# A change to a kernel

A Trainium2 kernel in raw Bass. Each change is traced through the code before it is run; then its result is given, and at the end why.

## The inputs

From the reference program:

~~~python
D_MODEL = 1024
BATCH = 1
SEQ = 256
DEPTH = 2
N_A_LAYERS = DEPTH // 2
N_B_LAYERS = DEPTH - N_A_LAYERS
M_HEADS = 4
M_DV = D_MODEL // M_HEADS
M_DK = M_DV // 2
M_CHUNK = 64
GATE_CAP = 15.0
M_QK_W = M_HEADS * M_DK
M_V_W = M_HEADS * M_DV
M_IN_COLS = 2 * M_QK_W + 2 * M_V_W + 2 * M_HEADS
M_SPLITS = [M_QK_W, 2 * M_QK_W, 2 * M_QK_W + M_V_W, 2 * M_QK_W + 2 * M_V_W, 2 * M_QK_W + 2 * M_V_W + M_HEADS]
A_HEAD_DIM = 64
A_Q_HEADS = D_MODEL // A_HEAD_DIM
A_KV_HEADS = 4
A_GROUP = A_Q_HEADS // A_KV_HEADS
WINDOW = 128
ROPE_DIM = A_HEAD_DIM // 4
ROPE_THETA = 500000.0
D_FF = 4 * D_MODEL
PLE_DIM = 256
LN_EPS = 1e-5
DEEPNORM_ALPHA = (2 * DEPTH) ** 0.25
DEEPNORM_BETA = (8 * DEPTH) ** -0.25
DEPTH_2 = 1
HEAD_DIM = 64
N_HEADS_NSA = 8
N_KV_NSA = 2
GROUP_NSA = N_HEADS_NSA // N_KV_NSA
N_HEADS_FOX = 8
MIX_WIDTH = (N_HEADS_NSA + N_HEADS_FOX) * HEAD_DIM
NSA_Q_W = N_HEADS_NSA * HEAD_DIM
NSA_KV_W = N_KV_NSA * HEAD_DIM
FOX_W = N_HEADS_FOX * HEAD_DIM
D_PLE = 256
def setup_inputs(seed=0):
    out = dict(first_inputs(seed))
    for name, value in second_inputs(seed + 1).items():
        if name != "x":
            out[name + "_2"] = value
    return out
def setup_inputs(seed=0):
    import zlib
    import numpy as np
    out = dict(_drawn_inputs(seed))
    spreads = {}
    factors = {'a_b_igate': 58.458,
     'a_head_norm_g': 8.0,
     'kv_b': 4.555,
     'b_b_q': 8.0,
     'b_sinks': 8.0,
     'ple_b_gate': 8.0,
     'ffn1_norm_2': 2.808,
     'q_norm_nsa_2': 4.938,
     'k_norm_cmp_2': 30.547,
     'k_norm_slc_2': 8.0,
     'k_norm_win_2': 8.0,
     'cmp_pos_k_2': 8.0,
     'cmp_pos_v_2': 25.809,
     'q_norm_fox_2': 4.44,
     'k_norm_fox_2': 3.766,
     'ffn2_norm_2': 4.224,
     'ple_gate_norm_2': 28.662,
     'ple_norm_2': 12.147,
     'out_norm_nsa_2': 3.624,
     'out_norm_fox_2': 3.8}
    for name, (base, spread) in spreads.items():
        noise = np.random.default_rng([zlib.crc32(name.encode()), seed]).standard_normal(out[name].shape)
        drawn = base * np.exp(spread * noise) if base else spread * noise
        out[name] = jnp.asarray(drawn.astype(out[name].dtype))
    for name, factor in factors.items():
        out[name] = (out[name] * factor).astype(out[name].dtype)
    return out
~~~

## The kernel

This version passes the check below. Parts that the changes do not touch are left out, as marked.

~~~python
import math
from contextlib import ExitStack
import numpy as np
import concourse.bass as bass
from concourse import mybir
F32 = mybir.dt.float32
F32R = mybir.dt.float32r
BF16 = mybir.dt.bfloat16
I32 = mybir.dt.int32
ALU = mybir.AluOpType
ACT = mybir.ActivationFunctionType
AX = mybir.AxisListType
P = 128
# ... lines 14 to 17 left out
BANK = 512
# ... lines 19 to 34 left out
N_CMP = (SEQ - CMP_BLOCK) // CMP_STRIDE + 1
# ... lines 36 to 39 left out
class Signal:
    def __init__(self, sem):
        self.sem, self.total = sem, 0
class Chain:
    def __init__(self, eng, steps):
        self.eng, self.steps = eng, steps
# ... lines 46 to 70 left out
def plan_weights(a):
# ... lines 72 to 75 left out
    def cols(w, n0, n1):
# ... lines 77 to 86 left out
    def mlp(up, down, hid, width):
# ... lines 88 to 90 left out
        def piece_down(c):
            cols(down[c * width:(c + 1) * width, :], 0, D)
# ... lines 93 to 99 left out
    def ple(gate, proj):
        cols(proj, 0, D)
        early.append(len(loads))
        for c in range(2):
            cols(gate, c * BANK, (c + 1) * BANK)
# ... lines 105 to 121 left out
    cols(a["b_w_q"][0], 512, 1024)
# ... lines 123 to 129 left out
    cols(a["w_in_2"][0], 512, 1024)
    cols(a["w_in_2"][0], 0, 512)
# ... lines 132 to 140 left out
    for n0 in (1816, 2328):
        cols(a["w_in_2"][0], n0, n0 + BANK)
# ... lines 143 to 147 left out
    slot_of, after, last, usual = [], [], None, []
# ... lines 149 to 161 left out
def parts_of(K, n):
    if K.slot_of[n] is None:
# ... lines 164 to 172 left out
    out, at = [], 0
# ... lines 174 to 197 left out
def split_high(K, act, n):
    if n < len(K.loads):
        act.wait_ge(K.slot_loaded[n % SLOTS], 16 * sum(len(K.loads[m]) for m in range(n % SLOTS, n + 1, SLOTS)))
        if K.part_after[n] is not None:
# ... lines 202 to 215 left out
def split_half_high(K, act, n, j):
    if n < len(K.loads) and half_of(load_size(K, n), j):
# ... lines 218 to 220 left out
        elif n == 0 or lo == 0:
            act.wait_ge(K.slot_loaded[n % SLOTS], 16 * sum(len(K.loads[m]) for m in range(n % SLOTS, n + 1, SLOTS)))
            if K.part_after[n] is not None:
# ... lines 224 to 235 left out
def weights_here(K, pe, n, half=1):
# ... lines 237 to 247 left out
    return K.nc.tensor.matmul(out, x[1], w[0], start=False, stop=stop)
# ... lines 249 to 275 left out
def up_rows(K, pe, c, q, first):
    nc = K.nc
    for half in range(2):
        w = [joined(x, KT // 2, BANK) for x in parts_of(K, first + half)]
        tiles = [(k, half * KT // 2 + k, j) for k in range(KT // 2) for j in range(2)]
        cols = lambda j: slice((2 * q + j) * P, (2 * q + j + 1) * P)
        for k, kk, j in tiles:
            if k % 2 == 0 and j == 0:
                weights_here(K, pe, first + half, k // 2)
            nc.tensor.matmul(K.psum[:, rows_bank(q, j), :].rearrange("p (a n) -> p a n", a=2), w[0][:, k, cols(j)],
                             K.xT_both[:, :, kk, :], start=kk == 0, stop=False)
        for k, kk, j in tiles:
            mm = nc.tensor.matmul(K.psum[:, rows_bank(q, j), 0:SEQ], w[1][:, k, cols(j)], K.xT[0][:, kk, :],
# ... lines 289 to 291 left out
        elif half == 1:
            mm.then_inc(K.filled.sem, 1)
def gated_bank(q, g):
    return 6 - 2 * q + g
def gated_rows(K, pe, q, first):
    nc = K.nc
    cols = slice(q * P, (q + 1) * P)
    for half in range(2):
# ... lines 300 to 302 left out
        for k, kk, g in tiles:
            nc.tensor.matmul(K.psum[:, gated_bank(q, g), :].rearrange("p (a n) -> p a n", a=2), w[0][:, k, g, cols],
                             K.xT_both[:, :, kk, :], start=kk == 0, stop=False)
        for k, kk, g in tiles:
            mm = nc.tensor.matmul(K.psum[:, gated_bank(q, g), 0:SEQ], w[1][:, k, g, cols], K.xT[0][:, kk, :],
# ... lines 308 to 310 left out
        elif half == 1:
            mm.then_inc(K.filled.sem, 1)
def feed_forward(K, count, width, gated, tail, embedding=False, rows={}):
# ... lines 314 to 321 left out
    fill0, act0, hid0 = K.filled.total, K.act_took.total, K.hidden_ready.total
# ... lines 323 to 338 left out
    K.filled.total += count
# ... lines 340 to 345 left out
    emb_load, emb_fill0, emb_took0 = K.next_load, K.filled.total, K.act_took.total
    if embedding:
        K.filled.total += 2 * TT - 1
# ... lines 349 to 371 left out
    def up_ready(eng, c, t):
        if t == 0:
            eng.wait_ge(K.filled.sem, fill0 + c + 1)
# ... lines 375 to 414 left out
    def _(pe):
        def up(c, t):
# ... lines 417 to 435 left out
            for half in range(2):
# ... lines 437 to 440 left out
                elif half == 1:
                    mm.then_inc(K.filled.sem, 1)
# ... lines 443 to 481 left out
        def embedding_piece(t, h):
# ... lines 483 to 491 left out
            mm.then_inc(K.load_used if i == 2 * TT - 1 else K.filled.sem, 1)
# ... lines 493 to 531 left out
    def _(act):
# ... lines 533 to 582 left out
        def own(step, *args):
            if step == "copy":
# ... lines 585 to 588 left out
                else:
                    act.wait_ge(K.filled.sem, emb_fill0 + i + 1)
# ... lines 591 to 594 left out
    def _(dve):
        for step, *args in steps():
            if step == "split":
                split_ahead(K, dve, "dve", *args)
            elif step == "hidden":
# ... lines 600 to 609 left out
                if gated and c >= 1:
                    both = hid[:, c % 2, t, 0:BANK]
                    if c >= 3:
                        dve.wait_ge(K.rows_high.sem, rhigh0 + TT * (c - 3) + t + 1)
                    nc.vector.tensor_tensor(both.rearrange("p (g n) -> p g n", g=2), gated_rows_halves(t)[0],
# ... lines 615 to 619 left out
                    nc.vector.tensor_tensor(both[:, 0:SEQ], both[:, 0:SEQ], row[:, :],
# ... lines 621 to 662 left out
class Tail:
    def __init__(self, K, kind, ready, order, gain=None, shift=None, step=None, column=None, lead=None, ready_x=False,
                 by_rstd=False):
        self.by_rstd = by_rstd
        self.ready_x, self.order = ready_x, order
        self.K, self.kind, self.ready, self.lead = K, kind, ready, lead
        self.gain, self.shift, self.step, self.column = gain, shift, step, column
        self.scaled = column is not None
        self.marks, self.row_loads = {}, list(K.row_loads)
        self.region, K.region = K.region, None
        self.stat0, self.rstd0 = K.stat_ready.total, K.rstd_ready.total
        self.rows0, self.square0 = K.rows_ready.total, K.square_ready.total
        self.turned0, self.high0, self.low0 = K.turned.total, K.high_turned.total, K.low_turned.total
        self.lead_load = K.next_load
        if kind == "layer":
            K.stat_ready.total += TT
            K.rows_ready.total += 2 * TT
        if kind == "root":
            K.rows_ready.total += 2 * TT if step is not None else 0
            K.square_ready.total += 2 * TT
        if kind != "plain":
            K.rstd_ready.total += TT
        K.turned.total += 2 * TT
        K.high_turned.total += 2 * TT
        K.low_turned.total += 2 * TT
        K.led = lead is not None
    def rows(self, eng, t, h):
        if self.kind == "layer" or self.step is not None:
# ... lines 691 to 699 left out
        K, nc = self.K, self.K.nc
# ... lines 701 to 766 left out
        K, nc = self.K, self.K.nc
# ... lines 768 to 788 left out
    def pe(self, pe, own=None):
        K, nc = self.K, self.K.nc
        for step, *args in self.order[0]():
# ... lines 792 to 801 left out
            elif step == "lead":
# ... lines 803 to 808 left out
                if half == 1:
                    mm.then_inc(K.filled.sem, 1)
# ... lines 811 to 813 left out
        K, nc = self.K, self.K.nc
# ... lines 815 to 833 left out
        at = first - h * KT // 2
        return self.K.psum[:, 4 + 2 * t + h, at * P:(at + n) * P].rearrange("p (k n) -> p k n", k=n)
    def scale(self, first):
        return self.K.cols[:, self.column + first:self.column + first + 1] if self.scaled else 1.0
# ... lines 838 to 1244 left out
def rotate_both(K, ch, x, table=1, done=None):
    nc = K.nc
    n = x.shape[2]
    at = table * TT * HALF
# ... lines 1249 to 1258 left out
    if done is None:
        ch.do(last)
    else:
        last.then_inc(done.sem, 1)
def taken_in(K, c, t):
    return {0: [(K.uqa[:, t, 512:640], 0, 128), (K.uqa[:, t, 768:896], 128, 256), (K.uqa[:, t, 640:768], 256, 384),
                (K.uv2[:, t, VSL:VWN], 384, 512)],
            1: [(K.uqa[:, t, 0:512], 0, 512)],
            2: [(K.uqa[:, t, 896:1024], 0, 128), (K.uv2[:, t, VWN:VF], 128, 280), (K.uv2[:, t, FL:VW], 280, 288)],
            3: [(K.uqf[:, t, 0:512], 0, 512)],
# ... lines 1269 to 1275 stand in the diff
        self.sc0, self.ms0, self.pr0 = K.scores_ready.total, K.masked_scores.total, K.probs_ready.total
        self.kp0, self.tu0 = K.probs_kept.total, K.probs_turned.total
# ... lines 1278 to 1284 stand in the diff
        K.mask_written.total += sum(self.filled)
        for signal in (K.scores_ready, K.masked_scores, K.probs_ready, K.probs_turned, K.values_ready):
            signal.total += self.n
        K.probs_kept.total += self.kept(self.n)
        K.act_turned.total += sum(by_act)
        K.dve_turned.total += self.n - sum(by_act)
        K.group_out.total += len(groups)
    def kept(self, i):
        return sum(1 for u in self.units[:i] if u["keep"] is not None)
    def tiles(self, u):
        return [(s, min(P, u["size"] - s)) for s in range(0, u["size"], P)]
    def copied(self, eng, i):
        if self.by_act[i]:
            eng.wait_ge(self.K.act_turned.sem, self.ac0 + sum(self.by_act[:i + 1]))
# ... lines 1299 to 1305 stand in the diff
        for pair in range(4):
            u = self.units[i + pair]
            nc.tensor.matmul(K.psum[:, self.banks[i], pair * n:(pair + 1) * n], u["q"], u["k"], start=pair == 0,
                             stop=False, skip_group_check=True)
        mask = self.units[i]["mask"][1].unsqueeze(1).broadcast_to([P, N_Q, N_CMP])
        nc.tensor.matmul(K.psum[:, self.banks[i], 0:4 * n], K.ident16[:, :], mask, start=False, stop=True,
                         skip_group_check=True).then_inc(K.scores_ready.sem, 4)
    def joint_maximum(self, dve, ch, i):
        K, nc, n = self.K, self.K.nc, 8 * N_CMP
        by_head = lambda x: x.rearrange("p (h n) -> p h n", n=N_CMP)
        dve.wait_ge(K.scores_ready.sem, self.sc0 + i + 4)
        scores, top = by_head(K.psum[:, self.banks[i], 0:n]), K.neg_max[:, 2 * i:2 * i + 8]
        ch.do(nc.vector.tensor_reduce(top, scores, AX.X, ALU.max, negate=True))
        dve.wait_ge(K.probs_turned.sem, self.tu0 + i)
        nc.vector.tensor_tensor(by_head(K.cmp_probs[:, :]), scores, top.unsqueeze(2).broadcast_to([P, 8, N_CMP]),
                                ALU.add).then_inc(K.masked_scores.sem, 4)
    def joint_keep(self, dve, ch, i):
        K, nc = self.K, self.K.nc
        probs = K.cmp_probs[:, :].rearrange("p (h n) -> p h n", n=N_CMP)
        dve.wait_ge(K.probs_ready.sem, self.pr0 + i + 4)
        ch.do(nc.vector.tensor_reduce(K.sums[:, 2 * i:2 * i + 8], probs, AX.X, ALU.add))
# ... lines 1327 to 1333 stand in the diff
        for n, u in enumerate(two):
            if self.filled[i + n]:
                pe.wait_ge(K.mask_written.sem, self.mw0 + sum(self.filled[:i + n + 1]))
            elif self.prior[i + n] is not None:
                pe.wait_ge(K.probs_ready.sem, self.pr0 + self.prior[i + n] + 1)
# ... lines 1339 to 1345 stand in the diff
        for n, u in enumerate(two):
            if self.filled[i + n]:
                continue
            out = self.pair(i + n)
            if u["size"] == P and u["fill"] is not None:
                whole = K.psum[:, self.banks[i + n], :].rearrange("p (a n) -> p a n", a=2)
                nc.tensor.matmul(whole[:, :, P:SEQ], K.ident16[:, :],
                                 K.window16[:, 0:P].unsqueeze(1).broadcast_to([P, 2, P]), start=False, stop=False,
                                 skip_group_check=True)
            if u["bias"] is not None:
# ... lines 1356 to 1359 left out
            nc.tensor.matmul(out[:, :, lo:lo + w], K.ident16[:, :], mask.unsqueeze(1).broadcast_to([P, 2, w]),
                             start=False, stop=True, skip_group_check=True).then_inc(K.scores_ready.sem, 1)
    def turn(self, pe, i):
        K, nc, u = self.K, self.K.nc, self.units[i]
        if u["joint"]:
            pe.wait_ge(K.probs_kept.sem, self.kp0 + self.kept(i) + 4)
            self.copied(pe, i - 1)
            nc.tensor.transpose(K.psum[0:8 * N_CMP, self.turn_bank, 0:P], K.cmp_probs[:, :],
# ... lines 1368 to 1370 left out
        if u["keep"] is not None:
# ... lines 1372 to 1374 left out
        for a in range(2):
            for j, (s, w) in enumerate(self.tiles(u)):
                tr = nc.tensor.transpose(K.psum[0:w, self.turn_bank, (2 * a + j) * P:(2 * a + j + 1) * P],
                                         self.probs[:, i % 3, a, s:s + w], K.ident[:, :])
        tr.then_inc(K.probs_turned.sem, 1)
    def values(self, pe, i):
        K, nc, u = self.K, self.K.nc, self.units[i]
        if u["joint"]:
            self.copied(pe, i + 3)
            pe.wait_ge(K.group_out.sem, self.og0 + i // 4)
            nc.tensor.matmul(K.psum[:, self.value_bank, :], self.probsT[i % self.depth][0:8 * N_CMP, 0:P],
# ... lines 1386 to 1391 left out
        for n in (i, i + 1):
            u = self.units[n]
            for a in range(2):
                at = u["cols"][a] % 8 * HD
                for j in range(len(tiles)):
                    for q in range(0, P, 32):
                        col = (2 * a + j) * P + q
                        mm = nc.tensor.matmul(K.psum[q:q + 32, self.value_bank, at:at + HD],
                                              self.probsT[n % self.depth][:, col:col + 32], u["v"][a][j], start=(j == 0),
                                              stop=(j == len(tiles) - 1))
        mm.then_inc(K.values_ready.sem, 2)
    def turned_values(self, pe, i, taken):
        K, nc, two = self.K, self.K.nc, self.units[i:i + 2]
# ... lines 1405 to 1407 left out
        tiles, t = self.tiles(two[0]), i // 2 % 2
        out = K.psum[:, self.value_bank, :].rearrange("p (a q) -> p a q", a=2)[:, :, t * P:(t + 1) * P]
        for j in range(len(tiles)):
            for n, u in enumerate(two):
                probs = self.probsT[(i + n) % self.depth].rearrange("p (a j q) -> p a j q", a=2, j=2)
                mm = nc.tensor.matmul(out[n * HD:(n + 1) * HD, :, :], u["v"][0][j], probs[:, :, j, :],
                                      start=t == 0, stop=j == len(tiles) - 1, skip_group_check=True)
        mm.then_inc(K.values_ready.sem, 2)
    def copy(self, eng, i):
        K, nc, u = self.K, self.K.nc, self.units[i]
# ... lines 1418 to 1420 left out
        if u["joint"]:
            nc.scalar.activation(self.probsT[i % self.depth][0:8 * N_CMP, 0:P], K.psum[0:8 * N_CMP, self.turn_bank, 0:P],
                                 ACT.Copy).then_inc(K.act_turned.sem, 4)
            return
        w = min(P, u["size"])
        if u["size"] > P:
            src, dst = K.psum[:, self.turn_bank, :], self.probsT[i % self.depth]
        else:
            src, dst = [z.rearrange("p (a j q) -> p a j q", a=2, j=2)[:, :, 0, :]
                        for z in (K.psum[0:w, self.turn_bank, :], self.probsT[i % self.depth][0:w, :])]
        if self.by_act[i]:
            nc.scalar.activation(dst, src, ACT.Copy).then_inc(K.act_turned.sem, 1)
        else:
            nc.vector.tensor_copy(dst, src).then_inc(K.dve_turned.sem, 1)
    def exponentials(self, act, i):
        K, nc, u = self.K, self.K.nc, self.units[i]
        if u["joint"]:
# ... lines 1438 to 1444 stand in the diff
            e = nc.scalar.activation(self.probs[:, i % 3, a, 0:u["size"]], self.pair(i)[:, a, :], ACT.Exp,
                                     bias=K.neg_max[:, u["cols"][a]:u["cols"][a] + 1],
                                     accum_out=K.sums[:, u["cols"][a]:u["cols"][a] + 1])
        e.then_inc(K.probs_ready.sem, 1)
    def fill(self, act, i):
        K, nc, u = self.K, self.K.nc, self.units[i]
        act.wait_ge(K.probs_ready.sem, self.pr0 + self.prior[i] + 1)
        nc.scalar.activation(self.pair(i), u["fill"].unsqueeze(1).broadcast_to([P, 2, u["size"]]),
                             ACT.Copy).then_inc(K.mask_written.sem, 1)
    def maximum(self, dve, ch, i):
# ... lines 1455 to 1460 stand in the diff
        top = K.neg_max[:, first:second + 1:second - first]
        m = nc.vector.tensor_reduce(top, self.pair(i), AX.X, ALU.max, negate=True)
        if u["sink"] is not None:
            ch.do(m)
            h = u["sink"]
            m = nc.vector.tensor_tensor(top, top, K.neg_sinks[:, h:h + 3:2], ALU.min)
        m.then_inc(K.masked_scores.sem, 1)
    def sink_logit(self, dve, p):
        K, nc = self.K, self.K.nc
        dve.wait_ge(K.masked_scores.sem, self.ms0 + 2 * p + 2)
        g = p // 2
        nc.vector.tensor_tensor(K.sink_share[:, 4 * p:4 * p + 4], K.neg_max[:, 4 * p:4 * p + 4],
                                K.neg_sinks[:, 4 * g:4 * g + 4], ALU.subtract).then_inc(K.sink_logits.sem, 1)
    def sink_exponential(self, act, p):
        K, nc = self.K, self.K.nc
# ... lines 1476 to 1478 left out
    def scale(self, dve, ch, p):
        K, nc = self.K, self.K.nc
# ... lines 1481 to 1485 left out
        for i in (2 * p, 2 * p + 1):
            u = self.units[i]
            for a, col in enumerate(u["cols"]):
                probs = self.probs[:, i % 3, a, 0:u["size"]]
                m = nc.vector.tensor_scalar(probs, probs, K.sums[:, col:col + 1], None, ALU.mult)
            m.then_inc(K.probs_kept.sem, 1)
    def keep(self, dve, ch, i):
        if self.units[i]["joint"]:
            self.joint_keep(dve, ch, i)
    def shares_of(self, dve, ch, g):
        K, nc = self.K, self.K.nc
        dve.wait_ge(K.probs_ready.sem, self.pr0 + 4 * g + 4)
        if self.units[4 * g]["joint"]:
# ... lines 1499 to 1501 left out
        if self.groups[g]["gate"] is not None:
            ch.do(nc.vector.tensor_tensor(K.recip[:, :], K.recip[:, :], self.groups[g]["gate"], ALU.mult))
    def group(self, dve, ch, g):
        K, nc = self.K, self.K.nc
        dve.wait_ge(K.values_ready.sem, self.va0 + 4 * g + 4)
        out = K.psum[:, self.value_bank, :].rearrange("p (h d) -> p h d", d=HD)
        z = self.groups[g]["z"]
        r = K.recip[:, :].unsqueeze(2).broadcast_to([P, 8, HD])
        z = z.rearrange("p (h d) -> p h d", d=HD)
        if not self.groups[g]["add"]:
            nc.vector.tensor_tensor(z, out, r, ALU.mult).then_inc(K.group_out.sem, 1)
            dve.wait_ge(K.group_out.sem, self.og0 + g + 1)
        else:
# ... lines 1515 to 1518 left out
            dve.wait_ge(K.z_added.sem, self.za0 + sum(x["add"] for x in self.groups[:g + 1]))
class Input:
    def __init__(self, K, src, buf):
        self.K, self.src, self.buf = K, src, buf
        self.turned0, self.high0, self.low0 = K.input_turned.total, K.input_high.total, K.input_low.total
        for signal in (K.input_turned, K.input_high, K.input_low):
            signal.total += PLE // P
        K.p_loads += 1
        self.loads = K.p_loads
    def sp(self, sp):
        K = self.K
        sp.dma_start(self.buf[:, :, :], self.src.rearrange("(t p) d -> p t d", p=P)).then_inc(K.p_loaded, 16)
    def pe(self, pe):
        K, nc = self.K, self.K.nc
# ... lines 1533 to 1541 left out
        K, nc = self.K, self.K.nc
# ... lines 1543 to 1546 left out
        K, nc = self.K, self.K.nc
# ... lines 1548 to 1551 left out
class OutProduct:
    def __init__(self, K, first, stat=None):
        self.K, self.first, self.sums0 = K, first, K.sums_ready.total
        self.stat = stat or stationary(K.xT)
        K.sums_ready.total += 3
# ... lines 1557 to 1562 left out
        K, n = self.K, self.first + load
# ... lines 1564 to 1575 left out
        K, n = self.K, self.first + load
# ... lines 1577 to 1589 left out
        K, n = self.K, self.first + load
# ... lines 1591 to 1602 left out
def sink_mixer(K, a, tail):
# ... lines 1604 to 1606 left out
    led, K.led = K.led, False
# ... lines 1608 to 1613 left out
    filled0, took0 = K.filled.total, K.dve_took.total
    K.filled.total += 3
# ... lines 1616 to 1623 left out
    units = []
    for g in range(4):
        for t in range(TT):
            for half in range(2):
                size = (t + 1) * P
                rows = slice(half * HD, (half + 1) * HD)
                units.append(dict(q=[K.attT1[rows, pair, t * P:(t + 1) * P] for pair in (2 * g, 2 * g + 1)],
                                  k=[K.keys1[rows, g, 0:size]] * 2, size=size, bias=None,
                                  keep=True, sink=4 * g + half, joint=False,
                                  cols=[8 * g + 4 * t + half + 2 * a for a in range(2)],
# ... lines 1634 to 1636 left out
    at = Units(K, units, [], K.probs1, K.probsT1, banks=[4 + i % 2 for i in range(16)], turn_bank=6, value_bank=7, by_act=[True] * 16)
    out = OutProduct(K, first + OUT, lambda kk, t: [x[:, kk, t * P:(t + 1) * P] for x in K.zT8])
    given = Input(K, a["p"][1, 0], K.p1)
    K.region = K.values_ready.sem, at.va0 + len(units)
# ... lines 1641 to 1875 left out
    def _(pe):
        for step, *args in pe_steps():
            if step == "dense":
# ... lines 1879 to 1906 left out
                elif k == 3 and half == 1:
                    mm.then_inc(K.filled.sem, 1)
# ... lines 1909 to 1989 left out
    def _(dve):
        ch = Chain(dve, K.dve_step)
        for step, *args in dve_steps():
            if step == "low":
                split_half_low(K, dve, first + args[0], args[1])
            elif step == "take":
# ... lines 1996 to 2000 left out
                if t == 0:
                    dve.wait_ge(K.filled.sem, filled0 + c + 1)
# ... lines 2003 to 2051 left out
def nsa_mixer(K, a, tail):
# ... lines 2053 to 2055 left out
    led, K.led = K.led, False
# ... lines 2057 to 2064 left out
    filled0, act0, dve0 = K.filled.total, K.act_took.total, K.dve_took.total
# ... lines 2066 to 2078 left out
    K.filled.total += 6
# ... lines 2080 to 2109 left out
    units, groups = [], []
    kinds = [("slc", 0), ("win", 0), ("slc", 1), ("cmp", 0), ("win", 1), ("cmp", 1), ("fox", 0), ("fox", 1)]
    for kind, t in kinds:
        q0, q1 = t * P, (t + 1) * P
        size = (t + 1) * P
        values = lambda at: [K.uv2[:, s, at:at + HD] for s in range(t + 1)]
        for n in range(4):
            kv, half = n // 2, n % 2
            pairs, rows = (2 * kv, 2 * kv + 1), slice(half * HD, (half + 1) * HD)
            two = [2 * pair + half for pair in pairs]
            u = dict(q=[K.attT2[rows, (12 if kind == "fox" else 0) + pair, q0:q1] for pair in pairs], size=size,
                     mask=(t * P, K.window16[:, P:SEQ]), bias=None, keep=None, sink=None, fill=None, joint=False,
                     cols=[2 * len(units) // 8 * 8 + h for h in two])
            if kind == "fox":
                u.update(k=[K.keysF[rows, pair, 0:size] for pair in pairs],
                         bias=[(K.sel16[:, h, :], K.fox16[:, 0:size]) for h in two],
                         v=[values(VF + h * HD) for h in two])
            elif kind == "cmp":
                u.update(q=K.attT2[:, n, q0:q1], k=K.cmp_kT[:, n // 2, :, :], size=N_CMP, keep=K.cmp_keep[:, t, :],
                         mask=(0, K.cmp_mask16[:, t, :]), joint=n == 0)
            else:
                first_key, vc = (0, VSL) if kind == "slc" else (2, VWN)
                u.update(k=[K.keys2[rows, first_key + kv, 0:size]] * 2, v=[values(vc + kv * HD)] * 2)
            units.append(u)
        z = K.z[:, t, 512:1024] if kind == "fox" else K.z[:, t, 0:512]
        gate = None
        if kind != "fox":
            which = ("cmp", "slc", "win").index(kind)
            gate = K.uv2[:, t, GA:VF].rearrange("p (h c) -> p h c", c=3)[:, :, which]
# ... lines 2139 to 2145 stand in the diff
    follow = tail(out.ready)
    heads = lambda c, h, part: (K.uqa if part < 3 else K.uqf)[:, :, c:c + h * HD].rearrange("p t (h d) -> p t h d",
                                                                                           d=HD)
    TILE_BANK = [2, 3, 6, 7, 1, 0, 1, 0]
    TILE_PART = [3, 3, 2, 4, 5, 5, 6, 6]
    TILE_ORDER = [2, 0, 1, 3, 4, 5, 6, 7]
    tile_index = TILE_ORDER.index
    z_col = K.col_of["out_nsa"]
    gains = lambda i, h: K.head_gain[:, i, :].unsqueeze(1).unsqueeze(1).broadcast_to([P, TT, h, HD])
# ... lines 2155 to 2157 left out
    def pe_steps():
# ... lines 2159 to 2170 left out
        yield "dense", 2, 0, 0, range(4)
        yield "tiles", 2
        yield "dense", 2, 1, 0, range(4)
        yield "tiles", 0
        yield "tiles", 1
        yield "cw1", 1, 0, range(4)
        yield "cw1", 1, 0, range(4, 8)
        yield "scores", 0
        yield "dense", 3, 0, 1, range(2)
# ... lines 2180 to 2186 stand in the diff
        yield "tiles", 3
        yield "turn", 2
        yield "fl",
        yield "cw1", 1, 1, range(4, 8)
        yield "scores", 4
        yield "turn", 3
        yield "dense", 3, 1, 0, range(2)
        yield "dense", 3, 1, 1, range(2)
        yield "dense", 3, 1, 1, range(2, 4)
        yield "turn", 4
# ... lines 2197 to 2203 stand in the diff
        yield "hidturn", 1
        yield "scores", 8
        yield "turn", 7
        yield "dense", 4, 0, 0, range(2)
        yield "dense", 4, 0, 1, range(2)
        yield "turn", 8
        yield "values", 4
        yield "values", 6
        yield "scores", 10
# ... lines 2213 to 2244 left out
        yield "tiles", 4
        yield "tiles", 5
        yield "values", 16
        yield "values", 18
        yield "turn", 20
        yield "tiles", 6
        yield "tiles", 7
        yield "values", 20
        yield "scores", 24
# ... lines 2254 to 2260 stand in the diff
        yield "values", 24
        yield "scores", 28
        yield "turn", 27
        yield "out", 1, 0, 1
        yield "zturn", 1, 0
        yield "values", 26
        yield "turn", 28
        yield "scores", 30
        yield "turn", 29
# ... lines 2270 to 2398 left out
    def dve_steps():
# ... lines 2400 to 2414 left out
        yield "mean", 1
        yield "take", 2, 1
        yield "rotate", 1
        yield "norm", 1
        yield "low", 9, 0
        yield "scores", 0
        yield "gain", 2
        yield "mean", 2
        yield "scores", 1
# ... lines 2424 to 2432 stand in the diff
        yield "low", 11, 1
        yield "low", 12, 1
        yield "scores", 4
        yield "low", 13, 0
# ... lines 2437 to 2444 stand in the diff
        yield "scores", 8
        yield "scores", 9
        yield "low", 13, 1
        yield "low", 14, 0
        yield "hidT", 1
        yield "scores", 10
        yield "scores", 11
        yield "group", 1
        yield "low", 14, 1
# ... lines 2454 to 2481 left out
        yield "scores", 20
        yield "low", 17, 0
        yield "keep", 20
        yield "zturn", 0, 0
        yield "group", 4
        yield "shares", 5
        yield "low", 17, 1
        yield "scores", 24
        yield "scores", 25
# ... lines 2491 to 2498 stand in the diff
        yield "scores", 28
        yield "scores", 29
        yield "low", 19, 0
        yield "group", 6
        yield "zturn", 1, 0
        yield "scores", 30
        yield "scores", 31
        yield "low", 19, 1
        yield "shares", 7
# ... lines 2508 to 2536 left out
    def _(pe):
        for step, *args in pe_steps():
            if step == "dense":
# ... lines 2540 to 2570 left out
                elif k == 3 and half == 1:
                    mm.then_inc(K.filled.sem, 1)
# ... lines 2573 to 2725 left out
    def _(act):
        for step, *args in act_steps():
            if step == "high":
                split_half_high(K, act, first + args[0], args[1])
            elif step == "take" and args[1] == 0:
                c, _ = args
                act.wait_ge(K.filled.sem, filled0 + c + 1)
# ... lines 2733 to 2805 left out
            elif step == "zturn":
# ... lines 2807 to 2810 left out
                for k in range(4):
                    kk = 4 * part + k
                    m = nc.scalar.activation(K.xT[0][:, kk, t * P:(t + 1) * P], K.psum[:, bank, k * P:(k + 1) * P],
                                             ACT.Copy, scale=K.cols[:, z_col + kk:z_col + kk + 1])
# ... lines 2815 to 2817 left out
    def _(dve):
        ch = Chain(dve, K.dve_step)
        for step, *args in dve_steps():
# ... lines 2821 to 2839 left out
            elif step == "mean":
# ... lines 2841 to 2844 left out
                ch.do(nc.vector.tensor_reduce(K.head_ms[:, :, 0, f:f + h],
                                              K.squares2[:, :, 0:h * HD].rearrange("p t (h d) -> p t h d", d=HD),
                                              AX.X, ALU.add))
# ... lines 2848 to 2872 left out
            elif step == "blocks":
# ... lines 2874 to 2876 left out
                for h in range(N_KV):
                    tok = K.kc2[:, which, h, :].rearrange("p (n s) -> p s n", s=CMP_STRIDE)
                    for half in range(2):
                        js = slice(half * JJ // 2, (half + 1) * JJ // 2)
                        m = nc.vector.tensor_tensor(
                            K.block_sum2[:, which, js, h * N_CMP:(h + 1) * N_CMP],
                            tok[:, 0:CMP_STRIDE:2, half:half + N_CMP],
                            K.cols[:, pos + half * JJ // 2:pos + (half + 1) * JJ // 2].unsqueeze(2).broadcast_to(
                                [P, JJ // 2, N_CMP]), ALU.add)
                m.then_inc(K.blocks_added.sem, 1)
            elif step == "picks":
                nc.vector.memset(K.block_sum2[:, :, :, nb:32], 0.0)
                nc.vector.tensor_reduce(K.cmp_heads[:, :], K.ident[:, 0:8 * N_CMP].rearrange(
                    "p (h n) -> p h n", n=N_CMP), AX.X, ALU.add)
                nc.vector.tensor_reduce(K.picks[:, :], K.ident[:, :].rearrange("p (c n) -> p n c", c=4), AX.X,
# ... lines 2892 to 2911 left out
            elif step == "ck":
# ... lines 2913 to 2921 left out
                ch.do(nc.vector.tensor_reduce(K.cmp_ms[:, 0:N_KV], K.cmp_sq2[:, :, :], AX.X, ALU.add))
# ... lines 2923 to 2982 left out
            elif step == "zturn":
# ... lines 2984 to 2986 left out
                for k in range(4):
                    kk = 4 * part + k
                    dst = [x[:, kk, t * P:(t + 1) * P] for x in K.xT]
                    m = nc.vector.scalar_tensor_tensor(dst[1], K.psum[:, bank, k * P:(k + 1) * P],
                                                       K.cols[:, z_col + kk:z_col + kk + 1], dst[0].bitcast(F32),
# ... lines 2992 to 3027 left out
def mlstm_mixer(K, a, tail):
# ... lines 3029 to 3039 left out
    K.col_of, n = {}, 0
    for name, vec in lists:
        K.col_of[name] = n
        n += vec.shape[0] // P
    K.n_cols = n
    K.small_loads = len(lists) + 9
# ... lines 3046 to 3051 left out
    K.region = K.values_ready.sem, H
    follow = tail(out.ready)
    bank = lambda c, t: 2 * ((c + 1) % 2) + t
# ... lines 3055 to 3057 left out
        return sum(len(mlstm_gated(K, b, s)) for b in range(c + 1) for s in range(TT) if (b, s) <= (c, t))
# ... lines 3059 to 3256 left out
    def _(sp):
# ... lines 3258 to 3280 left out
        sp.wait_ge(K.scores_ready.sem, H)
# ... lines 3282 to 3285 left out
    def _(pe):
# ... lines 3287 to 3289 left out
        for step, *args in pe_steps():
            if step == "dense":
# ... lines 3292 to 3301 left out
                if c == 0 and t == 0:
# ... lines 3303 to 3314 left out
                    if half == 1:
                        mm.then_inc(K.filled.sem, 1)
                    continue
                for k in ks:
# ... lines 3319 to 3321 left out
                    if c == 1:
                        for j in range(2):
                            cols = slice((2 * t + j) * P, (2 * t + j + 1) * P)
                            mm = product(K, K.psum[:, bank(c, t), j * SEQ:(j + 1) * SEQ],
                                         [w[0][:, k, cols], w[1][:, k, cols]], [x[:, kk, :] for x in K.xT],
# ... lines 3327 to 3332 left out
                elif k == 3 and half == 1:
                    mm.then_inc(K.filled.sem, 1)
# ... lines 3335 to 3381 left out
            elif step == "scores":
# ... lines 3383 to 3403 left out
                mm.then_inc(K.scores_ready.sem, 1)
# ... lines 3405 to 3455 left out
    def _(act):
# ... lines 3457 to 3459 left out
        for step, *args in act_steps():
# ... lines 3461 to 3468 left out
            elif step == "take":
                c, t = args
                if t == 0 and c < 7:
                    act.wait_ge(K.filled.sem, c + 1)
# ... lines 3473 to 3486 left out
            elif step == "colturn":
                act.wait_ge(K.cols_turned.sem, 1)
                nc.scalar.activation(K.cols[:, 0:K.n_cols], K.psum[:, 5, 0:K.n_cols],
# ... lines 3490 to 3510 left out
            elif step == "scores":
                h, = args
                act.wait_ge(K.scores_ready.sem, h + 1)
# ... lines 3514 to 3524 left out
            elif step == "zturn":
# ... lines 3526 to 3529 left out
                for k in range(4):
                    kk = 4 * part + k
                    m = nc.scalar.activation((K.zT, K.xT)[part][0][:, kk, t * P:(t + 1) * P],
                                             K.psum[:, Z_BANK[part][t], k * P:(k + 1) * P], ACT.Copy,
                                             scale=K.cols[:, z_col + kk:z_col + kk + 1])
# ... lines 3535 to 3539 left out
    def _(dve):
        ch = Chain(dve, K.dve_step)
        S, G = K.mstat, K.gates
# ... lines 3543 to 3554 left out
        for step, *args in dve_steps():
# ... lines 3556 to 3647 left out
            elif step == "zturn":
                t, part = args
                dve.wait_ge(K.z_high.sem, 2 * part + t + 1)
                for k in range(4):
                    kk = 4 * part + k
                    dst = [x[:, kk, t * P:(t + 1) * P] for x in (K.zT, K.xT)[part]]
                    m = nc.vector.scalar_tensor_tensor(dst[1], K.psum[:, Z_BANK[part][t], k * P:(k + 1) * P],
                                                       K.cols[:, z_col + kk:z_col + kk + 1], dst[0].bitcast(F32),
# ... lines 3656 to 3693 left out
    K.scores_ready.total += H
# ... lines 3695 to 3698 left out
    K.filled.total += IN
# ... lines 3700 to 3751 left out
def embed(K, tail, gate_bias=None, gain=None, rows={}, parts=()):
# ... lines 3753 to 3761 left out
    fill0, logit0, gate0, x0 = K.filled.total, K.logits_ready.total, K.gate_ready.total, K.updated.total
    sq0, st0, rs0 = K.square_ready.total, K.stat_ready.total, K.rstd_ready.total
    K.filled.total += 2 if tail else 3
    K.logits_ready.total += n if gate_bias is not None else 0
    K.gate_ready.total += n if tail else n + 1
    K.updated.total += n if tail else n + 1
    if gain is not None:
# ... lines 3769 to 3774 left out
    def columns(h, c):
        lo, hi = (0, BANK) if c is None else (c * BANK // 2, (c + 1) * BANK // 2)
        return slice(h * BANK + lo, h * BANK + hi)
    def gate_product(eng, h, t, c=None):
        if t == 0:
            eng.wait_ge(K.filled.sem, fill0 + h + 1)
        elif c == 0:
            eng.wait_ge(K.filled.sem, fill0 + 3)
# ... lines 3783 to 3795 left out
    def _(pe):
        def gate_piece(h, half, t, i, c=None):
            cols = slice(0, BANK) if c is None else slice(c * BANK // 2, (c + 1) * BANK // 2)
# ... lines 3799 to 3801 left out
            for k in (2 * i, 2 * i + 1):
                kk = half * KT // 2 + k
                mm = product(K, K.psum[:, 4 if c == 1 else 2 * t + h, cols], stationary(K.xT)(kk, t),
                             [x[:, k, cols] for x in w], kk == 0, kk == KT - 1)
            if i == 1 and c == 0:
                if half == 1:
                    mm.then_inc(K.filled.sem, 1)
            elif i == 1 and t == 1:
                mm.then_inc(K.load_used, 1)
            elif i == 1 and half == 1:
                mm.then_inc(K.filled.sem, 1)
# ... lines 3813 to 3835 left out
    def _(act):
        if gain is not None:
# ... lines 3838 to 3842 left out
        def sigmoid(h, t, c=None):
            s = columns(h, c)
            if gate_bias is None:
# ... lines 3846 to 3851 left out
            nc.scalar.activation(K.z[:, t, s], src, ACT.Sigmoid,
                                 scale=K.rstd[:, t:t + 1] if gate_bias is None else 1.0).then_inc(
# ... lines 3854 to 3869 left out
    def _(dve):
        ch = Chain(dve, K.dve_step)
        if gain is not None:
# ... lines 3873 to 3889 left out
        if gain is not None:
# ... lines 3891 to 3895 left out
        for t in range(TT if gate_bias is not None else 0):
# ... lines 3897 to 3908 left out
        else:
            for t in range(TT if gate_bias is not None else 0):
# ... lines 3911 to 3915 left out
    def _(pool):
        if gain is not None:
# ... lines 3918 to 3925 left out
def build(nc, a, out):
    K = Kit()
    K.nc = nc
    with ExitStack() as ctx:
# ... lines 3930 to 3933 left out
        K.ring = sb("ring", [P, SLOTS, SLOT])
        K.w_both = sb("w_both", [P, 2, PARTS, SLOT], F32R)
        K.wh, K.wl = [K.w_both[:, i, :, :] for i in range(2)]
        K.x = sb("x", [P, TT, D])
        K.xT_both = sb("xT", [P, 2, KT, SEQ], F32R)
        K.xT = [K.xT_both[:, i, :, :] for i in range(2)]
        shared = (nc.sbuf_base + 31) // 32 * 32
        K.spare = sb("spare", [P, 2 * HIDT])
        K.hidT = [nc.alloc_sbuf_tensor_at(name, [P, 2, 4, SEQ], F32R, offset=shared + 4 * i * HIDT)
                  for i, name in enumerate(("hidT_high", "hidT_low"))]
        K.z = sb("z", [P, TT, D])
        K.rows = sb("rows", [P, ROWS, D])
        K.psum = ctx.enter_context(nc.psum_tensor("psum", [P, NBANK, BANK], F32))
        K.ident = sb("ident", [P, P])
        K.sel = K.spare[:, 4 * SEQ:4 * SEQ + FOX * P].rearrange("p (f n) -> p f n", f=FOX)
        K.sel16 = sb("sel16", [P, FOX, P], BF16)
        K.fox16 = sb("fox16", [P, SEQ], BF16)
        K.fox_mid = sb("fox_mid", [FOX, SEQ], BF16)
        K.fox_rest = sb("fox_rest", [FOX, SEQ])
        K.ones = sb("ones", [P, SEQ])
        K.minus_half = sb("minus_half", [P, 32])
        K.causal = sb("causal", [P, SEQ])
        K.window = sb("window", [P, SEQ])
        K.cmp_mask = sb("cmp_mask", [P, TT, N_CMP])
        K.cmp_keep = sb("cmp_keep", [P, TT, N_CMP])
        K.inv_freq = sb("inv_freq", [P, HALF])
        K.cols = sb("cols", [P, 80])
        K.positions = sb("positions", [P, TT], I32)
        K.index = sb("index", [P, TT], I32)
        K.pos_f = sb("pos_f", [P, 2 * TT])
        K.angle = sb("angle", [P, 5, 2 * TT * HALF])
        K.cos_sin = sb("cos_sin", [P, 2, 2 * TT * HALF])
        K.rot = sb("rot", [P, 4, A_Q_HEADS, HALF])
        K.gate_bias = sb("gate_bias", [P, 3])
        K.sinks = sb("sinks", [P, A_Q_HEADS])
        K.head_gain = sb("head_gain", [P, 6, HD])
        K.stat = sb("stat", [P, TT, 6])
        K.rstd = sb("rstd", [P, TT])
        K.half_rstd = sb("half_rstd", [P, TT])
        K.bn = sb("bn", [P, TT, 2, 6])
        K.bn8 = sb("bn8", [P, TT * M_HEADS, 6])
        K.mean_var = sb("mean_var", [P, TT * M_HEADS, 2])
        K.mstat = sb("mstat", [P, 5, TT * M_HEADS])
        K.u_col = sb("u_col", [P, TT * M_HEADS])
        K.exp_m = sb("exp_m", [P, TT * M_HEADS])
        K.neg_max = sb("neg_max", [P, 64])
        K.sums = sb("sums", [P, 64])
        K.recip = sb("recip", [P, 8])
        K.head_ms = sb("head_ms", [P, TT, 3, 28])
        arena_at = (nc.sbuf_base + 31) // 32 * 32
        arena = sb("arena", [P, ARENA])
        K.early_high, K.early_low = [nc.alloc_sbuf_tensor_at(name, [P, SLOT], F32R, offset=arena_at + 4 * (EARLY + i * SLOT))
                                     for i, name in enumerate(("early_high", "early_low"))]
# ... lines 3987 to 3993 left out
        K.hid = cut(0, P, 2, TT, 512)
        K.hid_flat = cut(0, P, TT, D)
        K.rel = cut(2048, P, TT, 512)
        K.scratch = cut(3072, P, TT, D)
        K.e = K.scratch
        K.p = cut(5120, P, TT, PLE)
        flat = [h[:, :, :, :].rearrange("p b j n -> p (b j n)") for h in K.hidT]
        K.pT = [sb("pT_high", [P, PLE // P, SEQ], F32R), sb("pT_low", [P, PLE // P, SEQ], F32R)]
        K.qk = cut(0, P, TT, D)
        K.h_raw = cut(0, P, TT, M_HEADS, M_DV + 1)
        K.o = cut(2056, P, TT, D + 8)
        K.qkT = cut(4120, P, 2 * M_HEADS, SEQ)
        K.v_ext = cut(6168, P, TT, M_HEADS, M_DV + 1)
        K.decayed = cut(8224, P, 2, 3 * P)
        z_flat = K.z[:, :, :].rearrange("p t d -> p (t d)")
        K.zT = [h[:, 0, :, :] for h in K.hidT]
        K.decay = z_flat[:, 6 * P:12 * P].rearrange("p (b n) -> p b n", b=2)
        K.gates = K.rows[0:FOX, 2:4, :].rearrange("p r n -> p (r n)").rearrange("p (g n) -> p g n", g=8)
        SK = SEQ + 8
        QA_W = (A_Q_HEADS + A_KV_HEADS) * HD
        K.uqa = cut(0, P, TT, 1024)
        K.uqf = cut(2048, P, TT, 1024)
        K.uv2 = cut(4096, P, TT, VW)
        K.attT2 = cut(5696, P, 16, SEQ)
        K.keys2 = cut(5696 + 4 * SEQ, P, 4, SEQ)
        K.keysF = K.spare[:, 0:4 * SEQ].rearrange("p (j n) -> p j n", j=4)
        K.probsT2 = [cut(at, P, 512) for at in (0, 512, 7744, 8256)]
        K.group_tmp2 = cut(1024, P, 512)
        K.squares2 = K.z[:, :, 512:1024]
# ... lines 4023 to 4063 left out
        K.filled = Signal(sem("filled"))
# ... lines 4065 to 4093 left out
        K.scores_ready = Signal(sem("scores_ready"))
# ... lines 4095 to 4134 left out
        K.masked_scores = Signal(sem("masked_scores"))
# ... lines 4136 to 4229 left out
~~~

## The check

Each version is built for the chip and then run in the instruction-level simulator with its race detector on. The run must end, and the outputs must be finite and agree with the reference within bounds. A version can fail by a data race, a semaphore race, a deadlock, NaN or inf, wrong values, a read of memory that it has not written, or a refusal by the build. The simulator fills memory that was never written with NaN and refuses most reads of bytes that still belong to an earlier tile. The race detector takes semaphore waits and drains, with what follows from them, as order. Queue order serves between TensorE's matmuls and transposes, except in the row-tile case below; on another engine it does not order a compute instruction's write after an earlier compute instruction's read, whatever the distance. It also counts as data races, when nothing orders them, two engines on one PSUM bank and 32-partition quadrant, reads included; two matmuls from different row tiles of one tiling mode into one bank and quadrant; and two Pool instructions in which different Q7 cores both read or both write the same 16 partitions, the cores being counted from each operand's start partition. A wait on an engine's compute instruction covers its earlier compute instructions. Most reads of SBUF or PSUM bytes last written under another tensor's name are refused, padding included.

## Change 1, to the kernel above

~~~diff
--- before.py
+++ after.py
@@ -1269,7 +1269,7 @@
             4: [(K.uqf[:, t, 512:1024], 0, 512)],
             5: [(K.uv2[:, t, VF:FL], 0, 512)]}[c]
 class Units:
-    def __init__(self, K, units, groups, probs, probsT, banks, turn_bank, value_bank, by_act):
+    def __init__(self, K, units, groups, probs, probsT, banks, turn_bank, value_bank, by_act, fours=()):
         self.K, self.units, self.groups, self.n = K, units, groups, len(units)
         self.probs, self.probsT, self.depth = probs, probsT, len(probsT)
         self.banks, self.turn_bank, self.value_bank, self.by_act = banks, turn_bank, value_bank, by_act
@@ -1278,7 +1278,9 @@
         self.ac0, self.vc0 = K.act_turned.total, K.dve_turned.total
         self.va0, self.og0, self.za0 = K.values_ready.total, K.group_out.total, K.z_added.total
         K.z_added.total += sum(x["add"] for x in groups)
-        same = lambda i: [j for j in range(i) if banks[j] == banks[i]]
+        self.fours = fours
+        first_of = lambda i: next((f for f in fours if f <= i < f + 4), i)
+        same = lambda i: [j for j in range(first_of(i)) if banks[j] == banks[i]]
         self.prior = [same(i)[-1] if same(i) else None for i in range(self.n)]
         self.filled = [u["fill"] is not None and p is not None for u, p in zip(units, self.prior)]
         self.mw0 = K.mask_written.total
@@ -1299,7 +1301,9 @@
         else:
             eng.wait_ge(self.K.dve_turned.sem, self.vc0 + i + 1 - sum(self.by_act[:i + 1]))
     def pair(self, i):
-        return self.K.psum[:, self.banks[i], :].rearrange("p (a n) -> p a n", a=2)[:, :, 0:self.units[i]["size"]]
+        at = P if any(f + 2 <= i < f + 4 for f in self.fours) else 0
+        both = self.K.psum[:, self.banks[i], :].rearrange("p (a n) -> p a n", a=2)
+        return both[:, :, at:at + self.units[i]["size"]]
     def joint_scores(self, pe, i):
         K, nc, n = self.K, self.K.nc, 2 * N_CMP
         pe.wait_ge(K.probs_ready.sem, self.pr0 + self.prior[i] + 1)
@@ -1327,7 +1331,7 @@
         nc.vector.tensor_tensor(probs, probs, self.units[i]["keep"].unsqueeze(1).broadcast_to([P, 8, N_CMP]),
                                 ALU.mult).then_inc(K.probs_kept.sem, 4)
     def scores(self, pe, i):
-        K, nc, two = self.K, self.K.nc, self.units[i:i + 2]
+        K, nc, two = self.K, self.K.nc, self.units[i:i + (4 if i in self.fours else 2)]
         if two[0]["joint"]:
             self.joint_scores(pe, i)
             return
@@ -1339,7 +1343,7 @@
         for a in range(2):
             for n, u in enumerate(two):
                 mm = nc.tensor.matmul(self.pair(i + n)[:, a, :], u["q"][a], u["k"][a],
-                                      start=a == 0 and not self.filled[i + n],
+                                      start=a == 0 and n < 2 and not self.filled[i + n],
                                       stop=a == 1 and self.filled[i + n], skip_group_check=True)
                 if a == 1 and self.filled[i + n]:
                     mm.then_inc(K.scores_ready.sem, 1)
@@ -1438,7 +1442,8 @@
             act.wait_ge(K.masked_scores.sem, self.ms0 + i + 4)
             nc.scalar.activation(K.cmp_probs[:, :], K.cmp_probs[:, :], ACT.Exp).then_inc(K.probs_ready.sem, 4)
             return
-        act.wait_ge(K.masked_scores.sem, self.ms0 + i + 1)
+        four = next((f for f in self.fours if f <= i < f + 4), None)
+        act.wait_ge(K.masked_scores.sem, self.ms0 + (i + 1 if four is None else four + 4))
         if i >= 3:
             act.wait_ge(K.probs_turned.sem, self.tu0 + i - 2)
         for a in range(2):
@@ -1455,6 +1460,14 @@
         K, nc, u = self.K, self.K.nc, self.units[i]
         if u["joint"]:
             self.joint_maximum(dve, ch, i)
+            return
+        four = next((f for f in self.fours if f <= i < f + 4), None)
+        if four is not None:
+            dve.wait_ge(K.scores_ready.sem, self.sc0 + four + 4)
+            c = u["cols"][0]
+            top = K.neg_max[:, c:c + 7:2].rearrange("p (u a) -> p a u", u=2)
+            both = K.psum[:, self.banks[i], :].rearrange("p (a u n) -> p a u n", a=2, u=2)
+            nc.vector.tensor_reduce(top, both, AX.X, ALU.max, negate=True).then_inc(K.masked_scores.sem, 2)
             return
         dve.wait_ge(K.scores_ready.sem, self.sc0 + i + 1)
         first, second = u["cols"]
@@ -2139,7 +2152,7 @@
         groups.append(dict(z=z, gate=gate, add=kind in ("win", "cmp")))
     at = Units(K, units, groups, K.probs2, K.probsT2,
                banks=[(2 if i < 24 else 4) + i % 2 for i in range(32)], turn_bank=6,
-               value_bank=7, by_act=[True] * 32)
+               value_bank=7, by_act=[True] * 32, fours=(0, 4, 24))
     out = OutProduct(K, first + OUT)
     given = Input(K, a["p_2"][0, 0], K.p2)
     K.region = K.values_ready.sem, at.va0 + len(units)
@@ -2180,7 +2193,6 @@
         yield "dense", 3, 0, 0, range(2)
         yield "cw1", 1, 1, range(4)
         yield "turn", 0
-        yield "scores", 2
         yield "turn", 1
         yield "dense", 3, 0, 1, range(2, 4)
         yield "dense", 3, 0, 0, range(2, 4)
@@ -2197,7 +2209,6 @@
         yield "hidturn", 0
         yield "values", 0
         yield "values", 2
-        yield "scores", 6
         yield "turn", 5
         yield "dense", 3, 1, 0, range(2, 4)
         yield "turn", 6
@@ -2254,7 +2265,6 @@
         yield "out", 0, 0, 0
         yield "out", 0, 0, 1
         yield "turn", 24
-        yield "scores", 26
         yield "turn", 25
         yield "out", 1, 0, 0
         yield "turn", 26
@@ -2424,9 +2434,7 @@
         yield "sigmoid",
         yield "low", 9, 1
         yield "rotate", 2
-        yield "scores", 2
         yield "norm", 2
-        yield "scores", 3
         yield "low", 11, 0
         yield "shares", 0
         yield "gate", 0
@@ -2437,8 +2445,6 @@
         yield "scores", 5
         yield "gate", 2
         yield "group", 0
-        yield "scores", 6
-        yield "scores", 7
         yield "take", 3, 1
         yield "shares", 1
         yield "hidT", 0
@@ -2491,8 +2497,6 @@
         yield "group", 5
         yield "low", 18, 0
         yield "root", 1, 0
-        yield "scores", 26
-        yield "scores", 27
         yield "shares", 6
         yield "low", 18, 1
         yield "root2", 1, 0
~~~

### Trace

1. The hunks in order:
- `Units.__init__` gains `fours=()`.
- `prior` is now searched over `range(first_of(i))`.
- `pair` places the third and fourth unit of a four at column 128 of each 256-column half.
- `scores` takes four units for a first index in `fours`, and `start` also needs `n < 2`.
- `exponentials` waits for `masked_scores` at `four + 4`.
- `maximum` reduces two units of one bank at once, into four `neg_max` columns, and increments by 2.
- `nsa_mixer` passes `fours=(0, 4, 24)`.
- PE loses `"scores"` 2, 6 and 26. DVE loses 2, 3, 6, 7, 26 and 27.

2. Which units are these? `kinds` makes slc t=0 units 0-3, win t=0 units 4-7 and fox t=0 units 24-27. All have size 128. Banks are 2, 3, 2, 3 for units 0-3 and for 4-7, and 4, 5, 4, 5 for 24-27. The cmp units (12-15, 20-23) and every t=1 unit fall outside. `sink_mixer` passes no `fours`, so there `first_of(i)` is `i`, `at` is 0, and nothing changes.

3. Do four units fit in two banks? `pair(0)` is bank 2, columns 0-127 and 256-383. `pair(2)` is columns 128-255 and 384-511. Units 1 and 3 tile bank 3 the same way. The mask has `lo = t * P = 0` and is 128 wide, so it stays inside each `pair`. The regions are disjoint and together fill the bank.

4. Are the written-bits right? With a=0, n=0 starts on bank 2 and n=1 starts on bank 3, each clearing its whole bank. Then n=2 and n=3 have start False on columns whose bits are clear, so they overwrite. With a=1 all four overwrite likewise. The masks then accumulate. The Trainium skill's PSUM page gives this idiom: `first_mm` only on the first matmul in the bank, later groups on disjoint columns. No second start clears anyone's partial sums.

5. Could two row tiles hit one bank? `rows` comes from `half = n % 2`. Units 0 and 2 use rows 0-63 and bank 2. Units 1 and 3 use rows 64-127 and bank 3. Each bank keeps one row tile of the 64-row mode. Mask and bias matmuls use the full rows, another tiling mode, as in any pair. The same holds for 4-7 and 24-27.

6. Does the wide maximum put values in the right columns? Unit 0 has `cols` [0, 2] and unit 2 has [4, 6]. Unit 1 has [1, 3] and unit 3 has [5, 7]. For i=0, `K.neg_max[:, 0:7:2]` is 0, 2, 4, 6, and "(u a) -> a u" gives (a=0: 0, 4), (a=1: 2, 6). The input "(a u n)" has a stride of 256 and a u stride of 128, matching step 3. For i=1 the columns are 1, 3, 5, 7. For i=24 the base is 48, and i=25 ends at column 55 of 64. One PSUM input of [P, 2, 2, 128] and an fp32 SBUF output are legal on VectorE. `exponentials` reads `u["cols"][a]`, the same columns.

7. Semaphore counts. PE `"scores"` 0 increments `scores_ready` once per mask matmul, 4 in all. DVE waits `sc0 + 0 + 4` for i=0 and i=1. Each reduce adds 2 to `masked_scores`, 4 after both. ACT waits `ms0 + 4` for i=0..3. The second four goes to 8 on both. Unit 8 then waits `sc0 + 9` and `ms0 + 9`, unchanged. After the third four both stand at 28, and unit 28 waits for 29. Totals remain `self.n`.

8. Is reuse of the banks ordered? `prior` for 0-3 is None. For 4, 5, 6, 7 it is 2, 3, 2, 3, so PE waits `probs_ready` up to `pr0 + 4` before its first matmul, since the wait loop precedes the product loop. That covers ACT's reads of units 0-3, and ACT had waited for both DVE reduces. Units 8 and 9 have priors 6 and 7. Units 24-27 have None, and 28 and 29 have 26 and 27. DVE reads a bank only once all four units are written, and ACT only after both reduces, so no engine pair shares a bank.

9. Are q and k for units 2 and 3 written when `"scores"` 0 runs? They need attT2 slots 2, 3 and keys2 slots 0, 1. These are tiles 1 and 2; `"tiles"` 2, 0 and 1 are all issued earlier. The handler's wait is left out. But `TILE_BANK` puts tile 0 in bank 2 and tile 1 in bank 3, and units 0 and 1 write these with no prior. The passing kernel therefore already needed both tiles drained before `"scores"` 0, and that drain is the write of attT2. Tile 2 was needed already by unit 0's key.

10. Units 6 and 7 need keys2 slot 3, which lies in tile 3 with slot 2 that unit 4 uses. That is consistent. Units 26 and 27 need q slots 14, 15 (tile 5) and keysF 2, 3 (tile 7). `"tiles"` 4-7 all precede `"scores"` 24. Bank 0 holds tile 5 and then tile 7, so tile 5 is drained before tile 7 is written. The wait that would show tile 7 drained before `"scores"` 24 is left out; this stays open as a small risk.

11. Can the stricter waits form a cycle on the turns? `exponentials` 3 waits `probs_turned` at 1, from `turn` 0, which PE issues after `"scores"` 0. `"scores"` 4 needs exponentials 0-3, and `turn` 0, 1 and 2 precede it on PE. Exponentials 4-7 need at most `turn` 4, and PE does not need exponentials 6 or 7 before issuing `turn` 4. For 24-27, exponentials 27 needs `turn` 24, which precedes `"scores"` 28. No cycle here.

12. A second possible cycle: ACT's exponentials 0 now needs DVE's `"scores"` 1, behind `"gain"` 2 and `"mean"` 2. Exponentials 4 needs `"scores"` 5, behind `"low"` 13, 0. If ACT's list placed the square of part 2, or `"high"` 13, 0, after those exponentials, the engines would block. The ACT list is left out, so neither is shown. `"dense"` 2 finishes on PE before `"scores"` 0, so part 2's data exists early enough to be squared first. `"scores"` 24 and 25 are adjacent on DVE, so the third four has no such gap.

13. Are any removed steps still awaited? `"shares"` 0 waits `probs_ready` at 4, fed by exponentials 2 and 3, whose maxima come from `"scores"` 0 and 1. `"shares"` 1 and 6 follow likewise from 4, 5 and 24, 25. All six DVE steps and three PE steps went together.

14. Forecast: the printed lines show consistent layouts, bits, counts and reuse waits. The riskiest new access is the reduce over a bank shared by two units, closed by `dve.wait_ge(K.scores_ready.sem, self.sc0 + four + 4)`. The remaining doubt is the unseen ACT order (deadlock), then the unseen tile wait at 24 (a race). A pass is forecast.

Verdict before the run: it passes the check (chance of passing: 73 in 100).

### Result

The version passed the check.

## Why change 1 passed

A near version failed with a data race:

~~~text
PsumBankConflict: PSUM bank conflict (core 0): DVE READ(psum) and the earlier PE WRITE(psum) both use PSUM bank 2, partitions 0-31, and nothing orders them: the earlier instruction is PE instruction #4239 and engine DVE is only synchronized with PE instructions through #4237.
Prior Instruction I-5693 :  PE Matmult out=[dt.float32@psum_set+1152:[[4096, 128], [256, 2], [1, 128]]] in=[dt.bfloat16@window16_set+128:[[256, 128], [0, 2], [1, 128]], dt.bfloat16@ident16_set:[[128, 128], [1, 128]]] start_tensor_calc=False stop_tensor_calc=True tile_size=(128, 128) tile_position=(0, 0)  update:S[scores_ready]++1
[cut]
~~~

From that version to this one:

~~~diff
--- before.py
+++ after.py
@@ -1443,5 +1443,6 @@
             nc.scalar.activation(K.cmp_probs[:, :], K.cmp_probs[:, :], ACT.Exp).then_inc(K.probs_ready.sem, 4)
             return
-        act.wait_ge(K.masked_scores.sem, self.ms0 + i + 1)
+        four = next((f for f in self.fours if f <= i < f + 4), None)
+        act.wait_ge(K.masked_scores.sem, self.ms0 + (i + 1 if four is None else four + 4))
         if i >= 3:
             act.wait_ge(K.probs_turned.sem, self.tu0 + i - 2)
@@ -1460,4 +1461,12 @@
         if u["joint"]:
             self.joint_maximum(dve, ch, i)
+            return
+        four = next((f for f in self.fours if f <= i < f + 4), None)
+        if four is not None:
+            dve.wait_ge(K.scores_ready.sem, self.sc0 + four + 4)
+            c = u["cols"][0]
+            top = K.neg_max[:, c:c + 7:2].rearrange("p (u a) -> p a u", u=2)
+            both = K.psum[:, self.banks[i], :].rearrange("p (a u n) -> p a u n", a=2, u=2)
+            nc.vector.tensor_reduce(top, both, AX.X, ALU.max, negate=True).then_inc(K.masked_scores.sem, 2)
             return
         dve.wait_ge(K.scores_ready.sem, self.sc0 + i + 1)
@@ -2426,7 +2435,5 @@
         yield "low", 9, 1
         yield "rotate", 2
-        yield "scores", 2
         yield "norm", 2
-        yield "scores", 3
         yield "low", 11, 0
         yield "shares", 0
@@ -2439,6 +2446,4 @@
         yield "gate", 2
         yield "group", 0
-        yield "scores", 6
-        yield "scores", 7
         yield "take", 3, 1
         yield "shares", 1
@@ -2493,6 +2498,4 @@
         yield "low", 18, 0
         yield "root", 1, 0
-        yield "scores", 26
-        yield "scores", 27
         yield "shares", 6
         yield "low", 18, 1
~~~

The riskiest place is one PSUM bank shared by two units. `pair` puts units 0 and 2 in bank 2, at column offsets 0 and 128, and PE writes all four units in one `"scores"` 0.

The near version had DVE wait only for `self.sc0 + i + 1`, so unit 0's maximum could read bank 2 while PE still wrote unit 2. The message fits: `psum_set+1152` is 2 × 512 + 128, bank 2, column 128, the place of unit 2's mask matmul. It is PE #4239, while DVE is synchronized only through #4237, the distance between unit 0's and unit 2's mask matmuls. The message names no unit; units 0 and 2 are likely.

The rule comes from the check and the message: two engines on one bank and quadrant must be ordered, disjoint columns or not. The Trainium skill's PSUM page says the same.

Here `dve.wait_ge(K.scores_ready.sem, self.sc0 + four + 4)` puts each reduce after the fourth mask matmul. ACT's wait for `four + 4` puts its reads after both reduces, which add 2 each. Dropping that ACT wait alone: not run. PE returns to the bank only after `probs_ready` of the `prior` unit. `start=a == 0 and n < 2 and not self.filled[i + n]` clears each bank's bits once.

On a chip. No chip run of this version is shown, and a pass in the simulator leaves that open.

The trace in hindsight. The forecast was right. Step 8 decided it: DVE reads only after all four units are written, and ACT only after both reduces. Steps 4, 6 and 7 recount correctly.

Step 9 is false in "keys2 slots 0, 1" for units 2 and 3: `kv = n // 2` is 1 for both, so they use slot 1 alone; its conclusion stands.

Step 9's drained tiles, step 10's tile 7 and step 12's ACT order rest on left-out lines. The run settles these for the simulator: no deadlock, and no race over tile 7 before `"scores"` 24.

To carry over. When two units are packed into one PSUM bank and quadrant, check that every reader is ordered with every PE write to the bank, not only with those to its own columns, and that readers on different engines are ordered with each other.
